# A change to a kernel

A Trainium2 kernel in Tile. Each change is traced through the code before it is run; then its result is given, and at the end why.

## The inputs

From the reference program:

~~~python
D_MODEL = 2048
BATCH = 1
SEQ = 512
DEPTH = 1
HEAD_DIM = 64
ATT_WIDTH = 1024
RWKV_WIDTH = 1024
MIX_WIDTH = ATT_WIDTH + RWKV_WIDTH
N_ATT_HEADS = ATT_WIDTH // HEAD_DIM
N_RWKV_HEADS = RWKV_WIDTH // HEAD_DIM
DIL_PATTERNS = ((128, 1), (512, 4), (2048, 16))
ATT_BLOCK = 128
ROPE_THETA = 10000.0
DECAY_LORA = 64
AAA_LORA = 64
GATE_LORA = 160
NORM_EPS = 1e-5
LNX_EPS = 64e-5
SHIFT_WIDTH = 3 * RWKV_WIDTH + DECAY_LORA + AAA_LORA + GATE_LORA
IN_WIDTH = 4 * ATT_WIDTH + SHIFT_WIDTH + RWKV_WIDTH
kernel_name = 'hymba_rwkv7_dilated_attention_hybrid'
_first_inputs = setup_inputs
_narrow_inputs = setup_inputs
~~~

The reference program's inputs, by name, type and shape:

~~~text
x: float32 [1, 512, 2048]
norm_g: float32 [1, 2048]
w_in: float32 [1, 2048, 8480]
shift_mu: float32 [1, 3360]
w0: float32 [1, 1024]
w2: float32 [1, 64, 1024]
a0: float32 [1, 1024]
a2: float32 [1, 64, 1024]
g2: float32 [1, 160, 1024]
k_k: float32 [1, 1024]
k_a: float32 [1, 1024]
r_k: float32 [1, 16, 64]
lnx_g: float32 [1, 1024]
lnx_b: float32 [1, 1024]
w_out: float32 [1, 2048, 2048]
final_g: float32 [2048]
~~~

## The kernel

This version passes the check below.

~~~python
import math
from contextlib import ExitStack
import numpy as np
import concourse.bass as bass
import concourse.tile as tile
from concourse import mybir
from concourse.masks import make_identity
from concourse._compat import with_exitstack
F32 = mybir.dt.float32
F32R = mybir.dt.float32r
I32 = mybir.dt.int32
AF = mybir.ActivationFunctionType
ALU = mybir.AluOpType
AX = mybir.AxisListType
PSUM = bass.MemoryType.PSUM
DRAM = bass.MemoryType.DRAM
P = 128
T = 512
D = 2048
KT = D // P
NP = 8
C = 64
NCH = T // C
KAPPA = math.exp(-0.5)
EPS = 1e-5
LNX_EPS = 64e-5
VB = 352
PV = {}
_o = 0
for _n, _c in (("mu", 25), ("mu_gl", 2), ("w0", 8), ("a0", 8), ("k_k", 8), ("k_a", 8),
               ("r_k", 8), ("lnx_g", 8), ("lnx_b", 8), ("norm_g", 16)):
    PV[_n] = _o
    _o += _c
NPV = _o
@with_exitstack
def hymba_kernel(ctx: ExitStack, tc: tile.TileContext, xT, x, wa, wb, wo, pv, w2a2, g2, fg,
                 cst, rope, amask, bmask, out):
    nc = tc.nc
    ctx.enter_context(tc.manual_schedule())
    V, S, G, TE = nc.vector, nc.scalar, nc.gpsimd, nc.tensor
    hp = ctx.enter_context(tc.tile_pool(name="hp", bufs=1))
    cp = ctx.enter_context(tc.tile_pool(name="cp", bufs=1))
    wp = ctx.enter_context(tc.tile_pool(name="wp", bufs=3))
    kp = ctx.enter_context(tc.tile_pool(name="kp", bufs=1))
    sp = ctx.enter_context(tc.tile_pool(name="sp", bufs=4))
    pm = ctx.enter_context(tc.tile_pool(name="pm", bufs=4, space=PSUM))
    pp = ctx.enter_context(tc.tile_pool(name="pp", bufs=4, space=PSUM))
    dp = ctx.enter_context(tc.tile_pool(name="dp", bufs=1, space=DRAM))
    K2N, K4N, RAWN, AHEAD = 22, 8, 2, 2
    def k2(shape, name, dt=F32):
        return kp.tile(shape, dt, tag="k2", bufs=K2N, name=name)
    def k4(shape, name, dt=F32):
        return kp.tile(shape, dt, tag="k4", bufs=K4N, name=name)
    def ps(name, shape=(P, 512)):
        return pp.tile(list(shape), F32, tag="ps", name=name)
    def small(shape, name, bufs=12, dt=F32):
        return sp.tile(shape, dt, tag=f"s{shape[1]}", bufs=bufs, name=name)
    pvt = cp.tile([P, NPV], F32, name="pvt")
    nc.scalar.dma_start(pvt, pv)
    def col(n, i):
        return pvt[:, PV[n] + i:PV[n] + i + 1]
    csts = cp.tile([P, 386], F32, name="csts")
    nc.scalar.dma_start(csts, cst)
    ident = csts[:, 0:128]
    maskmq = csts[:, 128:256]
    bones = csts[:, 256:384]
    bmt = cp.tile([P, T], F32, name="bmt")
    nc.scalar.dma_start(bmt, bmask)
    dm = cp.tile([P, 256], F32, name="dm")
    nc.scalar.dma_start(dm, amask[:, 1280:1536])
    ones = cp.tile([P, P], F32, name="ones")
    V.memset(ones, 1.0)
    bonesr = cp.tile([P, P], F32R, name="bonesr")
    V.tensor_copy(bonesr, bones)
    hw0 = cp.tile([P, 16], F32, name="hw0")
    V.tensor_scalar(hw0, pvt[:, PV["w0"]:PV["w0"] + 16], 0.5, None, ALU.mult)
    hth, htl = [], []
    rstd = cp.tile([P, T], F32, name="rstd")
    rtok = cp.tile([P, 4], F32, name="rtok")
    kt_b, xt_b = [], []
    def prologue():
        acc = k2([P, T], "acc")
        feed.load()
        for k in range(KT):
            xk = k2([P, T], f"xk{k}")
            nc.sync.dma_start(xk, xT[k])
            if k == 7:
                feed.load()
            hh = hp.tile([P, T], F32R, tag=f"hh{k}", name=f"hh{k}")
            hl = hp.tile([P, T], F32R, tag=f"hl{k}", name=f"hl{k}")
            S.activation(hh, xk, AF.Copy, scale=col("norm_g", k))
            V.scalar_tensor_tensor(hl, xk, col("norm_g", k), hh.bitcast(F32), ALU.mult, ALU.subtract)
            if k == 0:
                G.tensor_tensor(acc, xk, xk, ALU.mult)
                feed.split(0)
                feed.split(1)
            else:
                sq = k2([P, T], f"xsq{k}")
                S.activation(sq, xk, AF.Square)
                G.tensor_tensor(acc, acc, sq, ALU.add)
            if k == 7:
                feed.split(0)
                feed.split(1)
                feed.load()
                feed.load()
            hth.append(hh)
            htl.append(hl)
        start(rms(acc), 8.0)
        for i in range(2):
            kts = []
            for h in range(2):
                kt = cp.tile([P, NCH, C], F32, name=f"kt{i}{h}")
                G.tensor_copy(kt[H[h]], ident[H[h], H[h]][:, None, :].to_broadcast([64, NCH, C]))
                kts.append(kt)
            kt_b.append(kts)
            xt = cp.tile([P, NCH, C], F32, name=f"xtf{i}")
            G.memset(xt, 0.0)
            xt_b.append(xt)
    def rms(acc):
        pr = ps("pr")
        TE.matmul(pr, ones, acc, start=True, stop=True)
        V.tensor_scalar(rstd, pr, 1.0 / D, EPS, ALU.mult, ALU.add)
        prt = ps("prt")
        for t in range(4):
            TE.matmul(prt[:, t:t + 1], acc[:, t * P:(t + 1) * P], ones[:, 0:1], start=True, stop=True)
        V.tensor_scalar(rtok, prt[:, 0:4], 1.0 / D, EPS, ALU.mult, ALU.add)
        S.activation(rstd, rstd, AF.Sqrt)
        S.activation(rtok, rtok, AF.Sqrt)
        V.reciprocal(rstd, rstd)
        V.reciprocal(rtok, rtok)
        yield 0.9, 0.0
    chunks = []
    class Feeder:
        def __init__(self):
            self.loaded = self.split_done = self.taken = 0
            self.raw, self.hl = {}, {}
        def load(self):
            i = self.loaded
            if i >= len(chunks):
                return
            self.loaded += 1
            src, shape, name = chunks[i]
            n = shape[1] * shape[2]
            raw = wp.tile([P, 1024], F32, tag="raw", bufs=RAWN, name=f"raw{i}_{name}")
            nc.sync.dma_start(raw[:, :n].rearrange("p (a b) -> p a b", b=shape[2]), src)
            self.raw[i] = raw
        def split(self, part, nparts=2):
            i = self.split_done
            if i >= len(chunks) or i not in self.raw:
                return
            src, shape, name = chunks[i]
            n = shape[1] * shape[2]
            if part == 0:
                self.hl[i] = (wp.tile([P, 1024], F32R, tag="whi", name=f"whi{i}"),
                              wp.tile([P, 1024], F32R, tag="wlo", name=f"wlo{i}"))
            hi, lo = self.hl[i]
            sl = slice(part * n // nparts, (part + 1) * n // nparts)
            raw = self.raw[i]
            S.activation(hi[:, sl], raw[:, sl], AF.Copy)
            V.tensor_tensor(lo[:, sl], raw[:, sl], hi[:, sl].bitcast(F32), ALU.subtract)
            if part == nparts - 1:
                self.split_done += 1
                del self.raw[i]
        def get(self):
            i = self.taken
            self.taken += 1
            src, shape, name = chunks[i]
            n = shape[1] * shape[2]
            hi, lo = self.hl.pop(i)
            return (hi[:, :n].rearrange("p (a b) -> p a b", b=shape[2]),
                    lo[:, :n].rearrange("p (a b) -> p a b", b=shape[2]))
        def tick(self, j):
            if self.split_done < self.taken + AHEAD:
                if j in (1, 3):
                    self.split(j // 2)
            if j == 4 and self.loaded < self.split_done + RAWN:
                self.load()
    feed = Feeder()
    sides = []
    deferred = []
    def spend(us):
        for s_ in sides:
            s_[1] -= us
    def pump(us):
        spend(us)
        for s_ in list(sides):
            while s_[1] <= 0:
                try:
                    cost, wait = next(s_[0])
                except StopIteration:
                    sides.remove(s_)
                    break
                s_[1] = 0
                spend(cost)
                s_[1] = wait
    def start(gen, wait=0.0):
        sides.append([gen, wait])
    def after(n, fn):
        deferred.append([n, fn])
    def step(us):
        for d_ in list(deferred):
            d_[0] -= 1
            if d_[0] <= 0:
                deferred.remove(d_)
                d_[1]()
        pump(us)
    items = []
    def add_a(nt, name, fn):
        for kc in range(2):
            chunks.append((wa[nt, :, kc * 8:kc * 8 + 8, :], (P, 8, P), name))
        items.append(("a", name, fn))
    def add_v(b, fn):
        for kc in range(8):
            chunks.append((wb[b, :, kc * 2:kc * 2 + 2, :], (P, 2, VB), f"v{b}"))
        items.append(("v", b, fn))
    def add_o(nb, fn):
        for kc in range(8):
            chunks.append((wo[nb, :, kc * 2:kc * 2 + 2, :], (P, 2, 512), f"o{nb}"))
        items.append(("o", nb, fn))
    def add_call(fn):
        items.append(("c", None, fn))
    def run_main():
        for kind, name, fn in items:
            if kind == "c":
                fn()
            elif kind == "a":
                acc_ps = pm.tile([P, T], F32, tag="mm", name=f"mm_{name}")
                for kc in range(2):
                    hi, lo = feed.get()
                    for kk in range(8):
                        k = kc * 8 + kk
                        TE.matmul(acc_ps, hi[:, kk, :], hth[k], start=(k == 0), stop=False)
                        step(0.216)
                        TE.matmul(acc_ps, hi[:, kk, :], htl[k], start=False, stop=False)
                        step(0.216)
                        TE.matmul(acc_ps, lo[:, kk, :], hth[k], start=False, stop=(k == KT - 1))
                        feed.tick(kk)
                        step(0.216)
                after(2, lambda f=fn, a=acc_ps: f(a))
            else:
                n = VB if kind == "v" else 512
                while deferred and kind == "v":
                    deferred.pop(0)[1]()
                pool, tag = (pp, "ps") if kind == "o" and name % 2 else (pm, "mm")
                acc_ps = [pool.tile([P, 512], F32, tag=tag, name=f"m{kind}{name}{t}") for t in range(4)]
                hs_, ls_ = (hth, htl) if kind == "v" else (mh, ml)
                for kc in range(8):
                    hi, lo = feed.get()
                    for kk in range(2):
                        k = kc * 2 + kk
                        for t in range(4):
                            o = acc_ps[t][:, 0:n]
                            tsl = slice(t * P, (t + 1) * P)
                            us = 0.216 * n / 512
                            TE.matmul(o, hs_[k][:, tsl], hi[:, kk, :], start=(k == 0), stop=False)
                            step(us)
                            TE.matmul(o, hs_[k][:, tsl], lo[:, kk, :], start=False, stop=False)
                            step(us)
                            TE.matmul(o, ls_[k][:, tsl], hi[:, kk, :], start=False, stop=(k == KT - 1))
                            feed.tick(kk * 4 + t)
                            step(us)
                after(2, lambda f=fn, a=acc_ps: f(a))
    def drain():
        while sides or deferred:
            step(1.0)
    def shift_evac(src, mu, name, rows=P, scaled=True):
        u = k2([P, T + 1], f"u_{name}")
        G.memset(u[:rows, 0:1], 0.0)
        if scaled:
            V.tensor_tensor(u[:rows, 1:T + 1], src, rstd[:rows], ALU.mult)
        else:
            S.copy(u[:rows, 1:T + 1], src)
        d = k2([P, T], f"d_{name}")
        G.tensor_tensor(d[:rows], u[:rows, 0:T], u[:rows, 1:T + 1], ALU.subtract)
        V.scalar_tensor_tensor(d[:rows], d[:rows], mu, u[:rows, 1:T + 1], ALU.mult, ALU.add)
        return d
    def flip_t(o, i, idn, row):
        if row == 0:
            TE.transpose(o, i, idn)
        else:
            TE.matmul(o, i, idn, start=True, stop=True)
    spill = {}
    def spill_out(key, t):
        d = dp.tile([P, T], F32, name=f"sp_{key}")
        nc.sync.dma_start(d, t)
        spill[key] = d
    H = [slice(0, 64), slice(64, 128)]
    state = {}
    scanned, solved = set(), set()
    def c3(t):
        return t.rearrange("p (c t) -> p c t", t=C)
    def hilo(src, name):
        hi = k2([P, T], f"h_{name}", F32R)
        lo = k2([P, T], f"l_{name}", F32R)
        S.activation(hi, src, AF.Copy)
        V.tensor_tensor(lo, src, hi.bitcast(F32), ALU.subtract)
        return hi, lo
    def pre(p, r, k, v):
        kt, xt = kt_b[p % 2], xt_b[p % 2]
        pc = slice(p * P, (p + 1) * P)
        wst = cp.tile([P, 2, P], F32, tag="wst", bufs=1, name=f"wst{p}")
        for h in range(2):
            nc.sync.dma_start(wst[H[h], 0, :], w2a2[0:64, pc])
            nc.sync.dma_start(wst[H[h], 1, :], w2a2[64:128, pc])
        wsh = cp.tile([P, 2, P], F32R, tag="wsh", bufs=1, name=f"wsh{p}")
        wsl = cp.tile([P, 2, P], F32R, tag="wsl", bufs=1, name=f"wsl{p}")
        S.activation(wsh, wst, AF.Copy)
        V.tensor_tensor(wsl, wst, wsh.bitcast(F32), ALU.subtract)
        kk = k2([P, T], f"kk{p}")
        S.activation(kk, k, AF.Copy, scale=col("k_k", p))
        sq = k2([P, T], f"sq{p}")
        S.activation(sq, kk, AF.Square)
        sqh, sql = hilo(sq, f"sq{p}")
        yield 0.0, 5.0
        pw = ps(f"pw{p}")
        TE.matmul(pw, wsh[:, 0, :], tws[0], start=True, stop=False)
        TE.matmul(pw, wsl[:, 0, :], tws[0], start=False, stop=True)
        sw = k2([P, T], f"sw{p}")
        S.activation(sw, pw, AF.Tanh, bias=hw0[:, p:p + 1], scale=0.5)
        V.tensor_scalar(sw, sw, 0.5, 0.5, ALU.mult, ALU.add)
        yield 0.43, 0.6
        pa = ps(f"pa{p}")
        TE.matmul(pa, wsh[:, 1, :], tws[1], start=True, stop=False)
        TE.matmul(pa, wsl[:, 1, :], tws[1], start=False, stop=True)
        a = k2([P, T], f"a{p}")
        S.activation(a, pa, AF.Tanh, bias=hw0[:, 8 + p:9 + p], scale=0.5)
        cum = k2([P, T], f"cum{p}")
        V.tensor_tensor_scan(cum, bmt, sw, 0.0, ALU.mult, ALU.add)
        V.tensor_scalar(a, a, 0.5, 0.5, ALU.mult, ALU.add)
        yield 0.43, 0.6
        pss = ps(f"pss{p}")
        TE.matmul(pss, bonesr, sqh, start=True, stop=False)
        TE.matmul(pss, bonesr, sql, start=False, stop=True)
        W = k2([P, NCH, C + 1], f"W{p}")
        G.memset(W[:, :, 0:1], 1.0)
        S.activation(W[:, :, 1:C + 1], c3(cum), AF.Exp, scale=-KAPPA)
        wi = k2([P, NCH, C], f"wi{p}")
        S.activation(wi, c3(cum), AF.Exp, scale=KAPPA)
        sss = k2([P, T], f"sss{p}")
        S.copy(sss, pss)
        yield 0.43, 0.6
        ssd = dp.tile([2, T], F32, name=f"ssd{p}")
        for h in range(2):
            nc.sync.dma_start(ssd[h:h + 1], sss[64 * h:64 * h + 1])
        ssb = sp.tile([P, 32], F32, tag="ssb", bufs=2, name=f"ssb{p}")
        for g in range(4):
            nc.sync.dma_start(ssb[32 * g:32 * g + 32, :], ssd.rearrange("h (b t) -> (h b) t", t=32))
        bt = k2([P, T], f"bt{p}")
        V.tensor_tensor(bt, kk, a, ALU.mult)
        while p >= 2 and p - 2 not in scanned:
            yield 0.0, 0.6
        wc = small([P, NCH], f"wc{p}")
        V.tensor_copy(wc[:, :, None], W[:, :, C:C + 1])
        F = [k4([P, NCH, P], f"F{h}_{p}") for h in range(2)]
        for h in range(2):
            G.tensor_tensor(F[h][H[h], :, C:P], c3(r)[H[h]], W[H[h], :, 1:C + 1], ALU.mult)
        for h in range(2):
            V.scalar_tensor_tensor(F[h][H[h], :, 0:C], c3(kk)[H[h]], -1.0, W[H[h], :, 0:C], ALU.mult, ALU.mult)
        V.tensor_tensor(c3(bt), c3(bt), wi, ALU.mult)
        yield 0.0, 1.3
        V.tensor_scalar(a, a, -1.0, col("k_a", p), ALU.add, ALU.mult)
        V.scalar_tensor_tensor(k, a, 1.0, k, ALU.add, ALU.mult)
        ktl = k2([P, T], f"ktl{p}")
        V.tensor_tensor(c3(ktl), c3(k), wi, ALU.mult)
        V.scalar_tensor_tensor(r, r, col("r_k", p), k, ALU.mult, ALU.mult)
        rh, rl = hilo(r, f"rk{p}")
        yield 0.0, 3.6
        mq = k4([P, NCH, P], f"mq{p}")
        mb = maskmq[:, None, :].to_broadcast([P, 4, P])
        for q in range(2):
            g1 = ps(f"g1_{p}{q}", (P, 4, P))
            for c4 in range(4):
                c = 4 * q + c4
                for h in range(2):
                    TE.matmul(g1[H[h], c4, :], bt[H[h], c * C:(c + 1) * C], F[h][H[h], c, :], start=True, stop=True)
            V.tensor_tensor(mq[:, 4 * q:4 * q + 4, :], g1, mb, ALU.mult)
            yield 1.0, 0.65
        md = dp.tile([2, NCH, 2, 32, 32], F32, name=f"md{p}")
        for h in range(2):
            for b in range(2):
                r0 = 64 * h + 32 * b
                nc.sync.dma_start(md[h, :, b].rearrange("c s t -> s c t"), mq[r0:r0 + 32, :, 32 * b:32 * b + 32])
        Mp = k4([P, 32, 32], f"Mp{p}")
        for g in range(4):
            nc.sync.dma_start(Mp[32 * g:32 * g + 32], md.rearrange("h c b s t -> (h c b) s t"))
        start(subst(p, Mp, ssb, xt), 6.0)
        for q in range(2):
            g2_ = ps(f"g2_{p}{q}", (P, 4, P))
            for c4 in range(4):
                c = 4 * q + c4
                for h in range(2):
                    TE.matmul(g2_[H[1 - h], c4, :], ktl[H[h], c * C:(c + 1) * C], F[h][H[h], c, :], start=True, stop=True)
            for h in range(2):
                V.tensor_tensor(F[h][H[1 - h], 4 * q:4 * q + 4, :], g2_[H[1 - h]], mb[H[1 - h]], ALU.mult)
            yield 1.0, 0.65
        A = [k2([P, NCH, C], f"A{h}_{p}") for h in range(2)]
        btok = k2([P, NCH, C], f"btok{p}")
        def tok(src, flip, name):
            t_ps = ps(name, (P, NCH, C))
            for c in range(NCH):
                for h in range(2):
                    ho = H[1 - h] if flip else H[h]
                    flip_t(t_ps[ho, c, :], src[H[h], c * C:(c + 1) * C], ident[H[h], H[h]], ho.start)
            return t_ps
        t_ps = tok(bt, False, f"tb{p}")
        S.copy(btok, t_ps)
        yield 0.8, 0.65
        t_ps = tok(ktl, True, f"tk{p}")
        for h in range(2):
            S.copy(kt[h][H[1 - h]], t_ps[H[1 - h]])
        yield 0.8, 0.65
        t_ps = tok(v, True, f"tv{p}")
        for h in range(2):
            S.copy(A[h][H[1 - h]], t_ps[H[1 - h]])
            G.memset(A[h][H[h], 0, :], 0.0)
        yield 0.8, 0.65
        pb = ps(f"pb{p}")
        TE.matmul(pb, bonesr, rh, start=True, stop=False)
        TE.matmul(pb, bonesr, rl, start=False, stop=True)
        bn = k2([P, T], f"bn{p}")
        V.tensor_tensor(bn, pb, v, ALU.mult)
        state[p] = dict(F=F, mq=mq, A=A, btok=btok, kt=kt, xt=xt, wc=wc, bn=bn)
        yield 0.43, 0.0
    SUBX = 7.0
    def subst(p, Mp, ssb, xt):
        while p >= 1 and p - 1 not in solved:
            yield 0.0, 0.6
        rn2 = sp.tile([P, 32], F32, tag="rn2", bufs=2, name=f"rn2_{p}")
        V.tensor_scalar(rn2, ssb, 1e-24, None, ALU.max)
        V.reciprocal(rn2, rn2)
        V.tensor_tensor(Mp, Mp, rn2[:, None, :].to_broadcast([P, 32, 32]), ALU.mult)
        XT = sp.tile([P, 8, 32], F32, tag="XT", bufs=1, name=f"XT{p}")
        tmp = sp.tile([P, 8, 32], F32, tag="Xtmp", bufs=1, name=f"Xtmp{p}")
        V.tensor_tensor(XT, dm.rearrange("p (c t) -> p c t", t=32), rn2[:, None, :].to_broadcast([P, 8, 32]), ALU.mult)
        yield 0.0, 1.5
        for j in range(31):
            n = 31 - j
            G.tensor_tensor(tmp[:, :, j + 1:32], XT[:, :, j:j + 1].to_broadcast([P, 8, n]),
                            Mp[:, j, j + 1:32][:, None, :].to_broadcast([P, 8, n]), ALU.mult)
            G.tensor_tensor(XT[:, :, j + 1:32], XT[:, :, j + 1:32], tmp[:, :, j + 1:32], ALU.add)
            yield 0.0, SUB0 + SUB1 * n
        solved.add(p)
        xd = dp.tile([2, NCH, 2, 32, 32], F32, name=f"xd{p}")
        xdf = xd.rearrange("h c b s t -> (h c b) s t")
        for g in range(4):
            nc.sync.dma_start(xdf[:, 8 * g:8 * g + 8, :], XT[32 * g:32 * g + 32])
        for h in range(2):
            for b in range(2):
                r0 = 64 * h + 32 * b
                nc.sync.dma_start(xt[r0:r0 + 32, :, 32 * b:32 * b + 32], xd[h, :, b].rearrange("c s t -> s c t"))
        yield 0.0, SUBX
        start(scan(p))
    HOP, SUB0, SUB1 = 0.86, 0.40, 0.04
    def scan(p):
        while p not in state or (p >= 1 and p - 1 not in scanned):
            yield 0.0, 0.6
        st = state.pop(p)
        F, mq, A, btok, kt, xt, wc = (st[n] for n in ("F", "mq", "A", "btok", "kt", "xt", "wc"))
        xn = k2([P, T], f"xn{p}")
        V.transpose(xn, xt.rearrange("p c t -> p (c t)"))
        yield 0.0, 1.0
        zp = ps(f"zp{p}", (P, NCH, C))
        for c in range(NCH):
            for h in range(2):
                r0 = 64 * h
                TE.matmul(zp[r0 + 32:r0 + 64, c, 0:32], mq[r0:r0 + 32, c, 32:64], xn[r0:r0 + 32, c * C:c * C + 32],
                          start=True, stop=True)
        zs = k2([P, NCH, 32], f"zs{p}")
        S.copy(zs[32:64], zp[32:64, :, 0:32])
        V.tensor_copy(zs[96:128], zp[96:128, :, 0:32])
        yield 1.0, 1.1
        for c in range(NCH):
            for h in range(2):
                r0 = 64 * h
                TE.matmul(zp[r0:r0 + 32, c, 32:64], zs[r0 + 32:r0 + 64, c, :], xt[r0 + 32:r0 + 64, c, 32:64],
                          start=True, stop=True)
        S.copy(xt[0:32, :, 32:64], zp[0:32, :, 32:64])
        V.tensor_copy(xt[64:96, :, 32:64], zp[64:96, :, 32:64])
        yield 1.0, 1.1
        Y = ps(f"Y{p}", (P, NCH, C))
        for c in range(NCH):
            sc = ps(f"sc{p}_{c}")
            for h in range(2):
                TE.matmul(sc[H[h], 0:64], F[h][:, c, 0:C], A[h][:, c, :], start=True, stop=True)
            R = small([P, C], f"R{p}_{c}", bufs=4)
            S.copy(R, sc[:, 0:64])
            yield 0.15, HOP + 0.2
            for h in range(2):
                TE.matmul(sc[H[h], 64:128], xt[H[h], c, :], R[H[h]], start=True, stop=True)
            U = small([P, C], f"U{p}_{c}", bufs=4)
            S.copy(U, sc[:, 64:128])
            for h in range(2):
                TE.matmul(Y[H[h], c, :], F[h][:, c, C:P], A[h][:, c, :], start=True, stop=False)
            if c < NCH - 1:
                for h in range(2):
                    TE.matmul(sc[H[h], 256:320], kt[h][:, c, :], A[h][:, c, :], start=True, stop=False)
            yield 0.45, HOP
            if c < NCH - 1:
                for h in range(2):
                    TE.matmul(sc[H[h], 256:320], btok[H[h], c, :], U[H[h]], start=False, stop=True)
                S.activation(A[0][H[0], c + 1, :], sc[H[0], 256:320], AF.Copy, scale=wc[H[0], c:c + 1])
                S.activation(A[1][H[1], c + 1, :], sc[H[1], 256:320], AF.Copy, scale=wc[H[1], c:c + 1])
            for h in range(2):
                TE.matmul(Y[H[h], c, :], mq[H[h], c, C:P], U[H[h]], start=False, stop=True)
            yield 0.45, HOP
        scanned.add(p)
        mean = small([P, NCH], f"mean{p}")
        V.tensor_reduce(mean, Y, AX.X, ALU.add)
        V.tensor_scalar(mean, mean, -1.0 / 64, None, ALU.mult)
        yc = k2([P, NCH, C], f"yc{p}")
        V.tensor_tensor(yc, Y, mean[:, :, None].to_broadcast([P, NCH, C]), ALU.add)
        ysq = k2([P, NCH, C], f"ysq{p}")
        S.activation(ysq, yc, AF.Square)
        yield 0.0, 1.9
        var = small([P, NCH], f"var{p}")
        V.tensor_reduce(var, ysq, AX.X, ALU.add)
        V.tensor_scalar(var, var, 1.0 / 64, LNX_EPS, ALU.mult, ALU.add)
        yield 0.0, 0.6
        rs = yield from rsqrt(var, f"gn{p}")
        V.tensor_tensor(yc, yc, rs[:, :, None].to_broadcast([P, NCH, C]), ALU.mult)
        yield 0.0, 9.0
        pt = ps(f"yT{p}", (P, NCH, C))
        for c in range(NCH):
            for h in range(2):
                flip_t(pt[H[h], c, :], yc[H[h], c, :], ident[H[h], H[h]], 64 * h)
        yb = k2([P, T], f"yb{p}")
        S.activation(yb, pt.rearrange("p c t -> p (c t)"), AF.Identity, bias=col("lnx_b", p), scale=col("lnx_g", p))
        G.tensor_tensor(yb, yb, st["bn"], ALU.add)
        yield 0.8, 2.5
        spill_out(f"y{p}", yb)
    def rsqrt(vv, name):
        n = vv.shape[1]
        t = small([P, n], f"rt_{name}")
        y = small([P, n], f"ry_{name}")
        V.tensor_scalar(t.bitcast(I32), vv.bitcast(I32), 1, None, ALU.logical_shift_right)
        V.tensor_scalar(y.bitcast(I32), t.bitcast(I32), -1.0, float(0x5F3759DF), ALU.mult, ALU.add)
        for _ in range(3):
            V.scalar_tensor_tensor(t, y, -0.5, y, ALU.mult, ALU.mult)
            V.tensor_tensor(t, t, vv, ALU.mult)
            V.scalar_tensor_tensor(y, t, 1.5, y, ALU.add, ALU.mult)
            yield 0.0, 0.7
        return y
    rp, am = [], []
    def att_consts():
        for i in range(2):
            c_ = k2([P, T], f"rope{i}")
            nc.sync.dma_start(c_, rope[i])
            G.tensor_tensor(c_, c_, rstd, ALU.mult)
            rp.append(c_)
        for i, (o_, n_) in enumerate(((0, 384), (384, 384), (768, 512))):
            m_ = k2([P, T], f"am{i}")
            nc.sync.dma_start(m_[:, 0:n_], amask[:, o_:o_ + n_])
            am.append(m_)
    def att_mask(t):
        return (am[0][:, 0:128], am[0][:, 128:384], am[1][:, 0:384], am[2])[t]
    vt = []
    glt = {}
    def v_alloc():
        for t in range(4):
            vt.append(k4([P, 3 * VB], f"vt{t}"))
    def v_evac(b, acc_ps):
        for t in range(4):
            dst = vt[t][:, b * VB:(b + 1) * VB]
            if t % 2:
                S.activation(dst, acc_ps[t][:, 0:VB], AF.Copy, scale=rtok[:, t:t + 1])
            else:
                V.tensor_scalar(dst, acc_ps[t][:, 0:VB], rtok[:, t:t + 1], None, ALU.mult)
        if b == 2:
            start(gl32(), 1.5)
    def sig(dst, src):
        S.activation(dst, src, AF.Tanh, scale=0.5)
        V.tensor_scalar(dst, dst, 0.5, 0.5, ALU.mult, ALU.add)
    def gl32():
        pg = ps("pg32")
        for t in range(4):
            TE.transpose(pg[0:32, t * P:(t + 1) * P], vt[t][:, 1024:1056], ident)
        d = shift_evac(pg[0:32], col("mu_gl", 1)[0:32], "gl32", rows=32, scaled=False)
        sig(d[0:32], d[0:32])
        yield 0.4, 6.0
        dup = k2([P, T], "dup32")
        for q in range(4):
            nc.sync.dma_start(dup[32 * q:32 * q + 32], d[0:32])
        yield 0.0, 3.0
        g = cp.tile([P, T], F32R, tag="ph", bufs=3, name="g32s")
        stack(g, dup, "g32", ((0, 32, False), (32, 64, True), (64, 96, False), (96, 128, True)))
        glt[2] = g
    rots = {}
    def rope_evac(g, i, p_):
        j, half = divmod(i, 2)
        m = rots.setdefault((g, j), {})
        if half == 0:
            for n, rr in ((0, 0), (3, 1)):
                m[n] = k2([P, T], f"m{n}_{g}{j}")
                V.tensor_tensor(m[n], p_, rp[rr], ALU.mult)
        else:
            for n, rr in ((1, 1), (2, 0)):
                m[n] = k2([P, T], f"m{n}_{g}{j}")
                V.tensor_tensor(m[n], p_, rp[rr], ALU.mult)
            G.tensor_tensor(m[0], m[0], m[1], ALU.subtract)
            G.tensor_tensor(m[2], m[2], m[3], ALU.add)
            start(assemble(g, j, (m[0], m[2])), 3.5)
    pairs = {}
    def assemble(g, j, rot):
        nm = "qk"[j]
        raws = []
        for pr_ in range(2):
            raw_ = k2([P, T], f"{nm}a_{g}{pr_}")
            for h in range(2):
                for i in range(2):
                    s0 = 32 * (2 * pr_ + h)
                    d0 = 64 * h + 32 * i
                    nc.sync.dma_start(raw_[d0:d0 + 32, :], rot[i][s0:s0 + 32, :])
            raws.append(raw_)
        yield 0.0, 4.5
        for pr_ in range(2):
            hi = k2([P, T], f"{nm}h_{g}{pr_}", F32R)
            S.activation(hi, raws[pr_], AF.Copy)
            lo = k2([P, T], f"{nm}l_{g}{pr_}", F32R)
            V.tensor_tensor(lo, raws[pr_], hi.bitcast(F32), ALU.subtract)
            pairs.setdefault(2 * g + pr_, {}).update({(nm, 0): hi, (nm, 1): lo})
            yield 0.0, 1.0
        if j == 1:
            start(att(g))
    def att(g):
        units = [(2 * g + pr_, t) for pr_ in range(2) for t in range(4)]
        po, ssb_, pts = {}, {}, {}
        for u in range(len(units) + 2):
            cost = 0.0
            if u < len(units):
                pair, t = units[u]
                tl_ = pairs[pair]
                n = max(256, 128 * (t + 1))
                nv = 128 * (t + 1)
                tsl = slice(t * P, (t + 1) * P)
                for h in range(2):
                    sc = ps(f"s{pair}{h}{t}")
                    TE.matmul(sc[:, 0:n], tl_["q", 0][H[h], tsl], tl_["k", 0][H[h], 0:n], start=True, stop=False)
                    TE.matmul(sc[:, 0:n], tl_["q", 0][H[h], tsl], tl_["k", 1][H[h], 0:n], start=False, stop=False)
                    TE.matmul(sc[:, 0:n], tl_["q", 1][H[h], tsl], tl_["k", 0][H[h], 0:n], start=False, stop=True)
                    ss = k2([P, T], f"ss{pair}{h}{t}")
                    nm = small([P, 1], f"nm{pair}{h}{t}")
                    V.tensor_tensor_reduce(ss[:, 0:nv], sc[:, 0:nv], att_mask(t), -0.125, 3.0e38,
                                           ALU.add, ALU.min, accum_out=nm)
                    den = small([P, 1], f"den{pair}{h}{t}")
                    S.activation(ss[:, 0:nv], ss[:, 0:nv], AF.Exp, bias=nm, scale=-1.0, accum_out=den)
                    ssb_[u, h] = (ss, den)
                    cost += 3 * n * 0.00042
            if 1 <= u <= len(units):
                pair, t = units[u - 1]
                nv = 128 * (t + 1)
                for h in range(2):
                    ss, den = ssb_.pop((u - 1, h))
                    pt = ps(f"pt{pair}{h}{t}")
                    for j in range(t + 1):
                        TE.transpose(pt[:, j * P:(j + 1) * P], ss[:, j * P:(j + 1) * P], ident)
                    pts_ = k2([P, T], f"pts{pair}{h}{t}")
                    S.copy(pts_[:, 0:nv], pt[:, 0:nv])
                    pts[u - 1, h] = pts_
                    cost += 0.11 * (t + 1)
            if u >= 2:
                pair, t = units[u - 2]
                tsl = slice(t * P, (t + 1) * P)
                if t == 0:
                    po[pair] = pm.tile([P, T], F32, tag="mm", name=f"po{pair}")
                for j in range(t + 1):
                    for h in range(2):
                        hd = (2 * pair + h) * 64
                        TE.matmul(po[pair][H[h], tsl], vt[j][:, hd:hd + 64], pts[u - 2, h][:, j * P:(j + 1) * P],
                                  start=(j == 0), stop=(j == t))
                    cost += 0.25
                del pts[u - 2, 0], pts[u - 2, 1]
                if t == 3:
                    if f"s{pair}" in spill:
                        o = yl.pop(pair)
                        V.tensor_tensor(o, o, po.pop(pair), ALU.mult)
                    else:
                        o = k2([P, T], f"o{pair}")
                        S.copy(o, po.pop(pair))
                    spill_out(f"o{pair}", o)
                elif t == 2 and f"s{pair}" in spill:
                    fetch_y(pair, f"s{pair}")
            yield cost, 1.6
            if u < len(units):
                for h in range(2):
                    ss, den = ssb_[u, h]
                    nv = 128 * (units[u][1] + 1)
                    V.reciprocal(den, den)
                    V.tensor_scalar(ss[:, 0:nv], ss[:, 0:nv], den, None, ALU.mult)
            yield 0.0, 1.6
    def gl128_evac(p_):
        d = shift_evac(p_, col("mu_gl", 0), "gl128")
        sig(d, d)
        glt[0] = cp.tile([P, T], F32R, tag="ph", bufs=3, name="g128h")
        glt[1] = cp.tile([P, T], F32R, tag="ph", bufs=3, name="g128l")
        S.activation(glt[0], d, AF.Copy)
        V.tensor_tensor(glt[1], d, glt[0].bitcast(F32), ALU.subtract)
    mix = [None] * 16
    yl = {}
    def fetch_y(idx, key):
        y = k2([P, T], f"yl{idx}")
        nc.sync.dma_start(y, spill[key])
        yl[idx] = y
    def gate_g(p):
        pc = slice(p * P, (p + 1) * P)
        gw = cp.tile([P, 2, P], F32, tag="wst", bufs=1, name=f"gw{p}")
        nc.sync.dma_start(gw[:, 0, :], g2[0:128, pc])
        for q in range(4):
            nc.sync.dma_start(gw[32 * q:32 * q + 32, 1, :], g2[128:160, pc])
        gh = cp.tile([P, 2, P], F32R, tag="wsh", bufs=1, name=f"gh{p}")
        gl = cp.tile([P, 2, P], F32R, tag="wsl", bufs=1, name=f"gl{p}")
        fetch_y(8 + p, f"y{p}")
        yield 0.0, 4.0
        S.activation(gh, gw, AF.Copy)
        V.tensor_tensor(gl[:, 0, :], gw[:, 0, :], gh[:, 0, :].bitcast(F32), ALU.subtract)
        S.activation(gl[0:64, 1, :], gw[0:64, 1, :], AF.Copy)
        V.tensor_tensor(gl[64:128, 1, :], gw[64:128, 1, :], gh[64:128, 1, :].bitcast(F32), ALU.subtract)
        yield 0.0, 2.0
        pg = ps(f"pg{p}")
        TE.matmul(pg, gh[:, 0, :], glt[0], start=True, stop=False)
        TE.matmul(pg, gh[:, 0, :], glt[1], start=False, stop=False)
        TE.matmul(pg, gl[:, 0, :], glt[0], start=False, stop=False)
        TE.matmul(pg, gl[:, 1, :], glt[2], start=False, stop=True)
        V.tensor_tensor(yl[8 + p], yl[8 + p], pg, ALU.mult)
        yield 0.86, 0.0
    def gate(idx, z_ps):
        y = yl.pop(idx, None)
        z = k2([P, T], f"zz{idx}")
        V.tensor_tensor(z, z_ps, rstd, ALU.mult)
        th = k2([P, T], f"zt{idx}")
        S.activation(th, z, AF.Tanh, scale=0.5)
        V.scalar_tensor_tensor(th, th, 1.0, z, ALU.add, ALU.mult)
        if y is None:
            V.tensor_scalar(th, th, 0.5, None, ALU.mult)
            spill_out(f"s{idx}", th)
            return
        V.scalar_tensor_tensor(y, th, 0.5, y, ALU.mult, ALU.mult)
        mix[idx] = y
    KO = list(range(8, 16)) + list(range(8))
    mh, ml = [], []
    def mix_split():
        for i, f in enumerate(KO):
            h_ = hp.tile([P, T], F32R, tag=f"hh{i}", name=f"mh{f}")
            l_ = hp.tile([P, T], F32R, tag=f"hl{i}", name=f"ml{f}")
            S.activation(h_, mix[f], AF.Copy)
            V.tensor_tensor(l_, mix[f], h_.bitcast(F32), ALU.subtract)
            mh.append(h_)
            ml.append(l_)
    fgt = []
    ssq = cp.tile([P, 16], F32, name="ssq")
    yt, xr = {}, {}
    def out_evac(nb, acc_ps):
        for t in range(4):
            y = k2([P, 512], f"y{nb}{t}")
            nc.sync.dma_start(y, x[t * P:(t + 1) * P, nb * 512:(nb + 1) * 512])
            xr[nb, t] = y
        for t in range(4):
            y = xr[nb, t]
            V.tensor_tensor(y, y, acc_ps[t], ALU.add)
            sqo = k4([P, 512], f"sqo{nb}{t}")
            S.activation(sqo, y, AF.Square, accum_out=ssq[:, t * 4 + nb:t * 4 + nb + 1])
            yt[t, nb] = y
    def final():
        for t in range(4):
            rs_ = small([P, 1], f"rs{t}")
            V.tensor_reduce(rs_, ssq[:, 4 * t:4 * t + 4], AX.X, ALU.add)
            V.tensor_scalar(rs_, rs_, 1.0 / D, EPS, ALU.mult, ALU.add)
            S.activation(rs_, rs_, AF.Sqrt)
            V.reciprocal(rs_, rs_)
            for nb in range(4):
                y = yt[t, nb]
                V.scalar_tensor_tensor(y, y, rs_, fgt[nb], ALU.mult, ALU.mult)
                nc.sync.dma_start(out[t * P:(t + 1) * P, nb * 512:(nb + 1) * 512], y)
    rkv = {}
    tlh = {}
    tws = []
    def lora_evac(p_):
        t_ = shift_evac(p_, col("mu", 24), "lora")
        S.activation(t_[0:64], t_[0:64], AF.Tanh)
        start(lora_stack(t_), 1.0)
    def stack(dst, src, name, groups):
        hi = k2([P, T], f"hi_{name}", F32R)
        S.activation(hi, src, AF.Copy)
        for r0, r1, islo in groups:
            if islo:
                V.tensor_tensor(dst[r0:r1], src[r0:r1], hi[r0:r1].bitcast(F32), ALU.subtract)
            else:
                S.activation(dst[r0:r1], src[r0:r1], AF.Copy)
    def lora_stack(t_):
        dup = [k2([P, T], f"dup{j}") for j in range(2)]
        for j in range(2):
            for h in range(2):
                nc.sync.dma_start(dup[j][H[h]], t_[H[j]])
        yield 0.0, 3.0
        for j in range(2):
            tw = cp.tile([P, T], F32R, tag="ph", bufs=3, name=f"tws{j}")
            stack(tw, dup[j], f"tws{j}", ((0, 64, False), (64, 128, True)))
            tws.append(tw)
    def rkv_evac(p, which, mi, p_):
        rkv[p, which] = shift_evac(p_, col("mu", mi), f"{which}{p}")
        if which == "v":
            start(pre(p, rkv.pop((p, "r")), rkv.pop((p, "k")), rkv.pop((p, "v"))), 1.0)
    add_a(0, "lora", lora_evac)
    for p in range(NP):
        add_a(1 + 8 + p, f"k{p}", lambda a, p=p: rkv_evac(p, "k", 8 + p, a))
        add_a(1 + p, f"r{p}", lambda a, p=p: rkv_evac(p, "r", p, a))
        add_a(1 + 16 + p, f"v{p}", lambda a, p=p: rkv_evac(p, "v", 16 + p, a))
    NZ = 4
    for p in range(NZ):
        add_a(42 + p, f"z{p}", lambda a, p=p: gate(p, a))
    add_call(v_alloc)
    for b in range(3):
        add_v(b, lambda a, b=b: v_evac(b, a))
    add_call(att_consts)
    for g in range(4):
        for i in range(4):
            add_a(25 + 4 * g + i, f"qk{g}{i}", lambda a, g=g, i=i: rope_evac(g, i, a))
    add_a(41, "gl128", gl128_evac)
    for p in range(NP):
        add_call(lambda p=p: start(gate_g(p), 0.5))
        add_a(50 + p, f"z{8 + p}", lambda a, p=p: gate(8 + p, a))
    for p in range(NZ, NP):
        add_call(lambda p=p: fetch_y(p, f"o{p}"))
        add_a(42 + p, f"z{p}", lambda a, p=p: gate(p, a))
    def pre_out():
        drain()
        for p in range(NZ):
            fetch_y(p, f"o{p}")
            mix[p] = yl.pop(p)
        mix_split()
        for nb in range(4):
            f_ = k2([P, 512], f"fg{nb}")
            nc.sync.dma_start(f_, fg[nb * 512:(nb + 1) * 512][None, :].to_broadcast([P, 512]))
            fgt.append(f_)
    add_call(pre_out)
    for nb in range(4):
        add_o(nb, lambda a, nb=nb: out_evac(nb, a))
    prologue()
    run_main()
    drain()
    final()
def _consts():
    i = np.arange(P)
    cst = np.zeros((P, 386), np.float32)
    cst[:, 0:128] = np.eye(P)
    s = (i % 64)[:, None]
    t = np.arange(64)[None, :]
    cst[:, 128:192] = t > s
    cst[:, 192:256] = t >= s
    cst[:, 256:384] = (i[:, None] // 64) == (i[None, :] // 64)
    cst[:, 384:386] = (i[:, None] // 64) == np.arange(2)[None, :]
    inv = (np.float32(10000.0) ** (-np.arange(0, 64, 2, dtype=np.float32) / np.float32(64))).astype(np.float32)
    ang = np.arange(T, dtype=np.float32)[:, None] * inv[None, :]
    rope = np.stack([np.tile(np.cos(ang).T, (4, 1)), np.tile(np.sin(ang).T, (4, 1))]).astype(np.float32)
    am = np.zeros((P, 1536), np.float32)
    o = 0
    for tt in range(4):
        tq = (tt * P + i)[:, None]
        sk = np.arange(128 * (tt + 1))[None, :]
        d = tq - sk
        c = ((d >= 0) & (d <= 128)).astype(np.float64) + ((d >= 0) & (d % 4 == 0)) + ((d >= 0) & (d % 16 == 0))
        am[:, o:o + 128 * (tt + 1)] = np.where(c > 0, 8.0 * np.log(np.maximum(c, 1.0)), -1e30)
        o += 128 * (tt + 1)
    cg = (i // 32)[:, None, None]
    cc = np.arange(8)[None, :, None]
    t32 = np.arange(32)[None, None, :]
    am[:, 1280:1536] = (t32 == cg * 8 + cc).reshape(P, 256)
    bm = np.ones((P, T), np.float32)
    bm[:, ::C] = 0.0
    return cst, rope, am, bm
def _layout(inp):
    f = {k: np.asarray(v) for k, v in inp.items()}
    A = 1024
    w = f["w_in"][0]
    base = 4 * A
    cols = []
    lo0 = base + 3 * A
    cols.append(np.arange(lo0, lo0 + 128))
    for blk in range(3):
        for p in range(8):
            cols.append(base + blk * A + p * P + np.arange(P))
    h4 = np.arange(4)[:, None]
    i32 = np.arange(32)[None, :]
    for g in range(4):
        for j in range(2):
            for half in range(2):
                cols.append((j * A + (4 * g + h4) * 64 + half * 32 + i32).reshape(-1))
    cols.append(np.arange(lo0 + 128, lo0 + 256))
    for p in range(8):
        cols.append(3 * A + p * P + np.arange(P))
    zr = base + 3 * A + 288
    for p in range(8):
        cols.append(zr + p * P + np.arange(P))
    nt = len(cols)
    cols = np.concatenate(cols)
    wa = w[:, cols].reshape(KT, P, nt, P).transpose(2, 1, 0, 3)
    vcols = np.concatenate([2 * A + np.arange(A), lo0 + 256 + np.arange(32)])
    wb = w[:, vcols].reshape(KT, P, 3, VB).transpose(2, 1, 0, 3)
    wo = f["w_out"][0].reshape(KT, P, 4, 512)
    wo = wo[list(range(8, 16)) + list(range(8))].transpose(2, 1, 0, 3)
    mu = f["shift_mu"][0]
    pv = np.zeros((P, NPV), np.float32)
    def put(n, i, v):
        pv[:len(v), PV[n] + i] = v
    for i in range(24):
        put("mu", i, mu[i * P:(i + 1) * P])
    put("mu", 24, mu[3072:3200])
    put("mu_gl", 0, mu[3200:3328])
    put("mu_gl", 1, mu[3328:3360])
    for n in ("w0", "a0", "k_k", "k_a", "lnx_g", "lnx_b"):
        for i in range(8):
            put(n, i, f[n][0][i * P:(i + 1) * P])
    rk = f["r_k"][0].reshape(-1)
    for i in range(8):
        put("r_k", i, rk[i * P:(i + 1) * P])
    for i in range(16):
        put("norm_g", i, f["norm_g"][0][i * P:(i + 1) * P])
    x = f["x"][0]
    cst, rope, am, bm = _consts()
    arrs = dict(xT=x.T.reshape(KT, P, T), x=x, wa=wa, wb=wb, wo=wo, pv=pv,
                w2a2=np.concatenate([f["w2"][0], f["a2"][0]], 0), g2=f["g2"][0], fg=f["final_g"],
                cst=cst, rope=rope, amask=am, bmask=bm)
    return {k: np.ascontiguousarray(v) for k, v in arrs.items()}
def kernel(**inputs):
    import concourse.bacc as _bacc
    from concourse.bass_utils import run_bass_kernel_spmd as _run
    arrs = _layout(inputs)
    nc = _bacc.Bacc("TRN2", target_bir_lowering=False, num_devices=1)
    arrays, args = {}, []
    for name, a in arrs.items():
        arrays[f"in_{name}_dram"] = a
        args.append(nc.dram_tensor(f"in_{name}_dram", a.shape, mybir.dt.from_np(a.dtype), kind="ExternalInput").ap())
    args.append(nc.dram_tensor("out_0_dram", (T, D), F32, kind="ExternalOutput").ap())
    with tile.TileContext(nc) as tc:
        hymba_kernel(tc, *args)
    r = _run(nc, [arrays], core_ids=[0])
    return np.asarray(r.results[0]["out_0_dram"]).reshape(1, T, D)
~~~

## The check

Each version is built for the chip and then run in the instruction-level simulator with its race detector on. The run must end, and the outputs must be finite and agree with the reference within bounds. A version can fail by a data race, a semaphore race, a deadlock, NaN or inf, wrong values, a read of memory that it has not written, or a refusal by the build. The simulator fills memory that was never written with NaN and refuses most reads of bytes that still belong to an earlier tile. Tile gives a tile its slot at its first write; tiles of one tag take their slots in the order in which the code first writes them, while other ready work may be reordered; a deadlock over slots is found when the kernel is built.

## Change 1, to the kernel above

~~~diff
--- before.py
+++ after.py
@@ -295,23 +295,29 @@
         S.activation(hi, src, AF.Copy)
         V.tensor_tensor(lo, src, hi.bitcast(F32), ALU.subtract)
         return hi, lo
-    def pre(p, r, k, v):
-        kt, xt = kt_b[p % 2], xt_b[p % 2]
+    wsp = {}
+    def wprep(p):
         pc = slice(p * P, (p + 1) * P)
         wst = cp.tile([P, 2, P], F32, tag="wst", bufs=1, name=f"wst{p}")
         for h in range(2):
-            nc.sync.dma_start(wst[H[h], 0, :], w2a2[0:64, pc])
-            nc.sync.dma_start(wst[H[h], 1, :], w2a2[64:128, pc])
+            nc.sync.dma_start(wst[H[h]], w2a2[:, pc].rearrange("(j p) n -> p j n", j=2))
+        yield 0.0, 5.0
         wsh = cp.tile([P, 2, P], F32R, tag="wsh", bufs=1, name=f"wsh{p}")
         wsl = cp.tile([P, 2, P], F32R, tag="wsl", bufs=1, name=f"wsl{p}")
         S.activation(wsh, wst, AF.Copy)
+        yield 0.0, 1.0
         V.tensor_tensor(wsl, wst, wsh.bitcast(F32), ALU.subtract)
+        wsp[p] = (wsh, wsl)
+    def pre(p, r, k, v):
+        kt, xt = kt_b[p % 2], xt_b[p % 2]
+        wsh, wsl = wsp.pop(p)
         kk = k2([P, T], f"kk{p}")
         S.activation(kk, k, AF.Copy, scale=col("k_k", p))
         sq = k2([P, T], f"sq{p}")
         S.activation(sq, kk, AF.Square)
+        yield 0.0, 1.5
         sqh, sql = hilo(sq, f"sq{p}")
-        yield 0.0, 5.0
+        yield 0.0, 1.5
         pw = ps(f"pw{p}")
         TE.matmul(pw, wsh[:, 0, :], tws[0], start=True, stop=False)
         TE.matmul(pw, wsl[:, 0, :], tws[0], start=False, stop=True)
@@ -363,8 +369,9 @@
         ktl = k2([P, T], f"ktl{p}")
         V.tensor_tensor(c3(ktl), c3(k), wi, ALU.mult)
         V.scalar_tensor_tensor(r, r, col("r_k", p), k, ALU.mult, ALU.mult)
+        yield 0.0, 3.0
         rh, rl = hilo(r, f"rk{p}")
-        yield 0.0, 3.6
+        yield 0.0, 1.0
         mq = k4([P, NCH, P], f"mq{p}")
         mb = maskmq[:, None, :].to_broadcast([P, 4, P])
         for q in range(2):
@@ -421,7 +428,7 @@
         V.tensor_tensor(bn, pb, v, ALU.mult)
         state[p] = dict(F=F, mq=mq, A=A, btok=btok, kt=kt, xt=xt, wc=wc, bn=bn)
         yield 0.43, 0.0
-    SUBX = 7.0
+    SUBX = 10.0
     def subst(p, Mp, ssb, xt):
         while p >= 1 and p - 1 not in solved:
             yield 0.0, 0.6
@@ -803,6 +810,7 @@
     for p in range(NP):
         add_a(1 + 8 + p, f"k{p}", lambda a, p=p: rkv_evac(p, "k", 8 + p, a))
         add_a(1 + p, f"r{p}", lambda a, p=p: rkv_evac(p, "r", p, a))
+        add_call(lambda p=p: start(wprep(p)))
         add_a(1 + 16 + p, f"v{p}", lambda a, p=p: rkv_evac(p, "v", 16 + p, a))
     NZ = 4
     for p in range(NZ):
~~~

### Trace

1. The diff, hunk by hunk.
 - `wprep(p)` is new. It takes the weight staging out of `pre`: tags `wst`, `wsh`, `wsl` in `cp` (bufs=1 each) and dict `wsp`. Four DMAs become two with a rearranged DRAM source.
 - `pre` pops `wsp[p]`. Its yield of 5.0 becomes 1.5 before `hilo(sq)` and 1.5 after it.
 - A yield of 3.0 now stands before `hilo(r)`, and the 3.6 after it becomes 1.0.
 - `SUBX` goes from 7.0 to 10.0, the wait between the `xt` DMAs and `start(scan(p))`.
 - The item list gets `add_call(lambda p=p: start(wprep(p)))` between r(p) and v(p).

2. Does the new DMA carry the same bytes? `w2a2` is [128, 1024], as w2 and a2 are 64 rows each. `w2a2[:, pc]` is [128, 128], and `"(j p) n -> p j n", j=2` gives [64, 2, 128], with element (p, j, n) equal to row 64j+p. The destination `wst[H[h]]` is [64, 2, 128]. Old row 0 was `w2a2[0:64]` and row 1 was `w2a2[64:128]`, the same map. The SBUF side steps partitions in dim 0 only, as the Trainium skill's DMA page demands. The source is DRAM with steps 1024, 65536, 1 and a contiguous last dim. Both halves h=0 and h=1 are written, so all 128 partitions are covered before `S.activation(wsh, wst, AF.Copy)`.

3. Is `wsp[p]` filled before `pre(p)` pops it? A pop too early would be a KeyError at build. The call item runs `start(wprep(p))` with wait 0, so the first `pump` in item v(p) issues the DMAs and sets wait 5.0. Each step spends 0.216, so about 24 steps later the cast is issued with wait 1.0. Five steps after that, `V.tensor_tensor(wsl, ...)` and `wsp[p] = (wsh, wsl)` follow. That is about step 30 of 48. Costs of other sides only shorten the waits through `spend(cost)`. `pre(p)` is started from `rkv_evac` two steps after item v(p) ends, with 1.0 more. The set comes first for p=0, 3 and 7 alike. `lambda p=p` binds the right p.

4. Can `wprep(p+1)` take the single `wsh`/`wsl` slots while `pre(p)` still has matmuls on them to emit? That would put a wait ahead of its own release. `pre(p)` emits `pw` at about 1.0+1.5+1.5 = 4.0 after its start and `pa` 0.6 later. `wprep(p+1)` starts after items k(p+1) and r(p+1), 96 steps or 20.7 us of main matmuls. No guard loop sits before `pa`; the first, `while p >= 2 and p - 2 not in scanned`, comes after `pss`. So the last reader of `wsh(p)` is emitted well before the next writer. `wst` is last read by `wsl(p)`, in the last segment of `wprep(p)`, which precedes as well. `gate_g` uses the same tags only after the z, v, qk and gl128 items, long after `pre(7)` has read them.

5. `tws[0]` is read in `pre(0)` about 2 us sooner. `lora_stack` starts after item 0 with waits 1.0 and 3.0, while `pre(0)` starts after three more items, about 31 us later. `tws` is filled.

6. The split around `hilo(sq)`: `sq` is written, then read by `hilo` after 1.5, and `sqh`/`sql` feed `pss` later. Nothing rewrites `sq` in between, and its slot is held until those readers. The other split is alike: `r` is updated in place, then `rh, rl = hilo(r, ...)` reads it; r came out of `rkv.pop`, so no one else holds it. Values are the same.

7. Does the later scan overfill k4 (8 slots)? Each pair uses F0, F1, mq, Mp. The guard `p - 2 not in scanned` stands before F(p) is first written, and `scanned.add` comes after the last reads of F and mq. So at most pairs p-1 and p hold 8 slots, whatever SUBX is. The shared `kt_b`, `xt_b` are rewritten after the same guard, so in program order behind scan(p-2).

8. At the end of the chain `vt` takes 4 k4 slots at `v_evac(0)`. After v(7), four z items and one v item pass: 4·10.4 + 192·0.1485 = 70 us, plus side costs. Scan(6) must be scanned by then. Time from v(p) end to scanned, own costs included: `pre` to `start(subst)` is about 1+3+1.8+1.3+4+1.3+3.3 = 15.7. Then 6.0, about 37 for `subst` (33.7 plus step rounding), 10.0, and about 39 for the scan come on top: about 108. A pair period is 31.1 plus some 19 of side cost, 50. So scanned(6) falls about 58 after v(7), before 70. With Mp(7) free as well after its solve, the slots suffice.

9. Does the change make `pre(p)` stall at its guard, with more k2 tiles alive? The old lead was 17.3 and SUBX 7, so the scan moves only about 1.4 us later, while the guard is reached about 2 us sooner. The guard is met near 107 on the clock of pair p-2, against 108 for scanned, so a stall of a step or two is possible. Live at the guard: r, k, v, a, kk, W, wi, bt (8); A0, A1, btok, bn of p-1 (4) and of p-2 (4); u and d of the next k tile (2) at most. That is 18 of 22.

10. The later peak is near `tok`: v, bt, ktl, rh, rl, A0, A1, btok, bn (9), p-1 with 4, p-2 with bn, yc, ysq or yb (3), and the next k and r tiles with one u (3): 19. If pair p-1 is in its scan, zs or xn adds one, 20. Tight, but inside 22. `hilo(r)` coming 3.0 later shortens the life of rh and rl, and in exchange r lives 3.0 longer, one tile for two.

11. PSUM: `pp` has 4 slots. The new yields do not sit between a `ps(...)` tile's first write and its last read: `hilo` touches SBUF only, and `wprep` uses no PSUM. Scans remain serial through `p - 1 not in scanned`, so the held tiles Y and sc do not double.

12. `XT` and `Xtmp` (bufs=1): `solved.add(p)` precedes the XT DMAs, but both are in one generator segment, so subst(p+1) writes XT after the reads are in the program. `ssb(p)`, bufs=2, replaces `ssb(p-2)`, whose solve ended more than 30 us before.

13. Engine legality: `wsh` is written as F32R by ScalarE, `wsl` by VectorE with both SBUF inputs starting at partition 0. These are the old instructions at another place.

14. Weighing: data and shapes are unchanged, and the new handover through `wsp` is ordered by about 18 steps. The riskiest new access is the single-slot `wsh`/`wsl` written ahead by `wprep(p+1)`, closed by the absence of any guard before `TE.matmul(pa, wsl[:, 1, :], tws[1], start=False, stop=True)` and the two items between. The remaining doubt is a k2 slot deadlock from the shifted overlap. The forecast is a pass.

Verdict before the run: it passes the check (chance of passing: 86 in 100).

### Result

The version deadlocked.

~~~text
DeadlockException: Deadlock detected!
Tile vt2_5688 (needed by I-6244, InstTensorScalarPtr from kernel.py::574) is waiting for a slot of tag 'k4' of pool 'kp' (bufs=8); all of that tag's slots are held by F0_6_4934, F0_7_5530, F1_6_4935, F1_7_5531, mq6_5034, mq7_5607, vt0_5686, vt1_5687.
Tile raw70_v1_6298 (needed by I-6299, InstDMACopy from kernel.py::145) is waiting for a slot of tag 'raw' of pool 'wp' (bufs=2); all of that tag's slots are held by raw68_v1_6155, raw69_v1_6222.
If the tiles on a line above must be live at the same time, raise bufs= for their tag or give some of them another tag.
  line 941, in kernel: with tile.TileContext(nc) as tc:
~~~

## Trying a fix

On the k4 line, vt2 is needed by the VectorE instruction of `v_evac(0)`. Pairs 6 and 7 hold six slots with F0, F1 and mq; vt0 and vt1 hold the rest. So `scan(6)`'s last reads are emitted only after this write. Step 8 sums the path once, but its guard waits for `scanned(p-2)`. Behind that guard the change adds 3.0 through `SUBX` and 0.4 around `hilo(r)`; where the guard binds, 3.4 can recur at pairs 2, 4 and 6, and time saved before it is lost. `SUBX = 10.0` is the main trigger. The raw line is likely a consequence. The repair can order scanned(6) before vt2. A wait in `v_evac(0)` does so at any `SUBX`; run_main calls it there outside `step`. Other k4 users, the sqo tiles, follow `drain()`.

~~~diff
--- before.py
+++ after.py
@@ -567,4 +567,6 @@
             vt.append(k4([P, 3 * VB], f"vt{t}"))
     def v_evac(b, acc_ps):
+        while b == 0 and NP - 2 not in scanned:
+            step(0.216)
         for t in range(4):
             dst = vt[t][:, b * VB:(b + 1) * VB]
~~~

Once 6 is in `scanned`, its F0, F1 and mq can be released. Pair 7 then needs at most four k4 slots, Mp included, and the four vt tiles take the other four: eight. The loop ends, as the sides need neither `pm` nor vt. Scans keep their order, and `pp` and k2 are used as before. The risk is a k2 or PSUM shortage hidden behind this deadlock, when scan(7) overlaps the v and qk items; it weighs little. Chance of passing: 85 in 100.

The patched version passed the check.

The run confirms that `vt2` gets its slot once 6 is in `scanned`, and no k2 or PSUM shortage showed. It does not measure the delay per pair or prove a trigger line. The patch cures the fault for the check; it was not run on a chip. It gives up emitting v(1) matmuls between steps of `scan(6)` while the loop waits. A loop in the item before v(0) is an untested alternative.

## Why change 1 failed

The rule comes from the code and the message: under `tc.manual_schedule()`, `scan(6)` must here have emitted its last reads of F before `v_evac(0)` writes the third `vt` tile. Before the change only the `yield` budgets ensured this; the guards on `scanned` cover the pair tiles, and none covered `vt`.

On a chip. The build stops while the instructions are being ordered, so no program exists and nothing reaches a chip.

The trace in hindsight. Step 8 reached the right place and closed it wrongly: "scanned(6) falls about 58 after v(7), before 70". It took one pair's latency of 108 with no carry-over from earlier pairs. Step 9 had the missing fact, that `while p >= 2 and p - 2 not in scanned` is about to bind, but dismissed it as "a stall of a step or two".

By the trace's own figures, guard to scanned is about 8.6 + 6 + 37 + 10 + 39 = 100.6, against about 100.2 for two pair periods. Once the guard binds, the excess is added again at pairs 2, 4 and 6. These rough figures give 0.4 a time; the full 3.4 recurs only if the path filled two periods without the change. Even three times 3.4 is 10.2, less than the margin of 12, so on these figures the carry alone does not account for the deadlock, and the sums must be off as well. A margin of 12 made of such rough sums could not close the step. The accumulated delay is an estimate, not measured by a run. The patched version does not rest on it, since its loop waits for 6 in `scanned`.

Step 7 is right for pairs alone, since its guard covers no `vt` tile. Step 14 placed the remaining doubt on k2, the wrong tag.

To carry over. When a change lengthens a wait in a chain of generators that recurs from pair to pair, carry the delay through the guards to the last pair. Then compare it with the first unguarded write that needs the same tag's slots, here `vt` in `k4`.
